# A change to a kernel

A Trainium2 kernel in raw Bass. Each change is traced through the code before it is run; then its result is given, and at the end why.

## The inputs

From the reference program:

~~~python
D_MODEL = 1024
BATCH = 1
SEQ = 1024
DEPTH = 2
DEC_BATCH = 8
DEC_SEQ = 1
PAST_LEN = 1024
PAGE_SIZE = 128
N_MIXERS = 2
N_CONV_LAYERS = (DEPTH + 1) // 2
N_ATTN_LAYERS = DEPTH // 2
CONV_WIDTH = 31
N_HEADS = 16
N_KV_HEADS = 4
HEAD_DIM = D_MODEL // N_HEADS
GROUP = N_HEADS // N_KV_HEADS
ROT_DIM = HEAD_DIM // 4
ROPE_THETA = 500000.0
WINDOW = 128
BLOCK = 128
D_FF = 11 * D_MODEL // 4
FFN_CONV_WIDTH = 3
EPS = 1e-6
kernel_name = "hybrid_conformer_conv_swa_sink_convffn_step"
_drawn_inputs = setup_inputs
def setup_inputs(seed: int = 0) -> dict:
    key = jax.random.key(seed)
    ks = jax.random.split(key, 26)
    def nrm(k, shape, scale=1.0):
        return jax.random.normal(k, shape, jnp.float32) * scale
    buf = min(WINDOW, PAST_LEN)
    qkv_w = (N_HEADS + 2 * N_KV_HEADS) * HEAD_DIM
    return {
        "x_prompt": nrm(ks[0], (BATCH, SEQ, D_MODEL)),
        "x_sample": nrm(ks[1], (DEC_BATCH, DEC_SEQ, D_MODEL)),
        "state_conv": nrm(ks[2], (N_CONV_LAYERS, DEC_BATCH, CONV_WIDTH - 1, D_MODEL), 0.5),
        "cache_k": nrm(ks[3], (N_ATTN_LAYERS, DEC_BATCH, buf, N_KV_HEADS, HEAD_DIM)),
        "cache_v": nrm(ks[4], (N_ATTN_LAYERS, DEC_BATCH, buf, N_KV_HEADS, HEAD_DIM)),
        "state_ffn": nrm(ks[5], (DEPTH, DEC_BATCH, FFN_CONV_WIDTH - 1, D_FF)),
        "norm_mix": 1.0 + nrm(ks[6], (DEPTH, D_MODEL), 0.01),
        "norm_ffn": 1.0 + nrm(ks[7], (DEPTH, D_MODEL), 0.01),
        "norm_final": 1.0 + nrm(ks[8], (D_MODEL,), 0.01),
        "conv_w_pw1": nrm(ks[9], (N_CONV_LAYERS, D_MODEL, 2 * D_MODEL), D_MODEL ** -0.5),
        "conv_b_pw1": nrm(ks[10], (N_CONV_LAYERS, 2 * D_MODEL), 0.01),
        "conv_w_dw": nrm(ks[11], (N_CONV_LAYERS, CONV_WIDTH, D_MODEL), CONV_WIDTH ** -0.5),
        "conv_b_dw": nrm(ks[12], (N_CONV_LAYERS, D_MODEL), 0.01),
        "conv_ln_g": 1.0 + nrm(ks[13], (N_CONV_LAYERS, D_MODEL), 0.01),
        "conv_ln_b": nrm(ks[14], (N_CONV_LAYERS, D_MODEL), 0.01),
        "conv_w_pw2": nrm(ks[15], (N_CONV_LAYERS, D_MODEL, D_MODEL), D_MODEL ** -0.5),
        "conv_b_pw2": nrm(ks[16], (N_CONV_LAYERS, D_MODEL), 0.01),
        "attn_w_qkv": nrm(ks[17], (N_ATTN_LAYERS, D_MODEL, qkv_w), D_MODEL ** -0.5),
        "attn_sinks": nrm(ks[18], (N_ATTN_LAYERS, N_HEADS), 0.5),
        "attn_w_o": nrm(ks[19], (N_ATTN_LAYERS, N_HEADS * HEAD_DIM, D_MODEL), (N_HEADS * HEAD_DIM) ** -0.5),
        "ffn_w_in": nrm(ks[20], (DEPTH, D_MODEL, 2 * D_FF), D_MODEL ** -0.5),
        "ffn_w_dw": nrm(ks[21], (DEPTH, FFN_CONV_WIDTH, D_FF), FFN_CONV_WIDTH ** -0.5),
        "ffn_b_dw": nrm(ks[22], (DEPTH, D_FF), 0.01),
        "ffn_w_down": nrm(ks[23], (DEPTH, D_FF, D_MODEL), D_FF ** -0.5),
    }
def setup_inputs(seed=0):
    import zlib
    import numpy as np
    out = dict(_drawn_inputs(seed))
    spreads = {}
    factors = {'norm_mix': 4.711,
     'norm_ffn': 5.08,
     'norm_final': 34.863,
     'conv_b_pw1': 5.357,
     'conv_b_dw': 4.128,
     'conv_ln_g': 7.02,
     'conv_ln_b': 8.0,
     'conv_b_pw2': 4.699,
     'attn_sinks': 64.0,
     'ffn_b_dw': 8.0}
    for name, (base, spread) in spreads.items():
        noise = np.random.default_rng([zlib.crc32(name.encode()), seed]).standard_normal(out[name].shape)
        drawn = base * np.exp(spread * noise) if base else spread * noise
        out[name] = __import__('jax').numpy.asarray(drawn.astype(out[name].dtype))
    for name, factor in factors.items():
        out[name] = (out[name] * factor).astype(out[name].dtype)
    return out
~~~

## The kernel

This version passes the check below. Parts that the changes do not touch are left out, as marked.

~~~python
from contextlib import ExitStack, contextmanager
import numpy as np
import concourse.bass as bass
from concourse import mybir
F32 = mybir.dt.float32
F32R = mybir.dt.float32r
ALU = mybir.AluOpType
ACT = mybir.ActivationFunctionType
AX = mybir.AxisListType.X
P = 128
D = 1024
KT = D // P
SEQ = 1024
NS = 8
T = SEQ + NS
NCH = 3
CH = T // NCH
BANK = 512
NB = SEQ // P
F = 2816
FT = F // P
# ... lines 22 to 27 stand in the diff
GROUP = 4
# ... lines 29 to 32 left out
EPS = 1e-6
SCALE = HD ** -0.5
# ... lines 35 to 38 left out
R_MIX, R_FFN, R_FIN, R_B1, R_DW, R_BDW, R_LNG, R_LNB, R_B2 = 0, 2, 4, 5, 7, 38, 39, 40, 41
NPAR = 42
FR_W, FR_B, FR_ST, NFR = 0, 3, 4, 20
C_ID, C_ONE, C_PERM, C_SEL = 0, 128, 256, 384
# ... lines 43 to 67 left out
class Count:
    def __init__(self):
        self.n, self.turn = 0, 0
    def up(self):
        self.n += 1
        return 1
    def next(self, by=1):
        self.n += by
        return self.at()
    def at(self, back=0):
        assert self.n - back > 0, "no wait is for less than one signal"
        return self.turn + (self.n - back)
    def due(self, back=0):
        return self.n - back > 0
@contextmanager
def turns(eng, first, last, counts):
    start = {c: c.n for c in counts}
    with eng.Fori(first, last) as i:
        for c, per in counts.items():
            c.turn = (i - first) * per if first else i * per
        yield i
        for c, per in counts.items():
            assert c.n - start[c] == per, (c.n - start[c], per)
    for c, per in counts.items():
        c.turn, c.n = 0, start[c] + per * (last - first)
def build(nc, a):
    ctx = ExitStack()
    with ctx:
        def sb(name, shape, dt=F32, stack=ctx):
            return stack.enter_context(nc.sbuf_tensor(name, shape, dt))
        def sem(name):
            return ctx.enter_context(nc.semaphore(name))
# ... lines 100 to 102 left out
        CST = sb("CST", [P, NCONST])
        PAR = sb("PAR", [P, KT, NPAR])
        FPAR = sb("FPAR", [P, FT, 2 * NFR])
        TOK = sb("TOK", [P, 4, NB + 1])
# ... lines 107 to 112 stand in the diff
            GSPLIT = sb("GSPLIT", [P, 2, WKP], F32R, s)
            sb("skip_tile_4", [P, WKP], F32, s)
            DIAGB = sb("DIAGB", [P, 2, NT - NTA, P], F32R, s)
            sb("skip_tiles_6_8", [P, 4 * WKP - 2 * (NT - NTA) * P], F32, s)
            DIAGA = sb("DIAGA", [P, 2, NTA, P], F32R, s)
        WK = sb("WK", [P, 9, WKP])
        GKEEP = sb("GKEEP", [P, 2, FT, 2 + NS])
        PBLK = sb("PBLK", [P, NS, NS, NH])
        TAPLO = WK[:, 6, 256:256 + KT * NT].rearrange("p (m k) -> p m k", m=KT)
# ... lines 122 to 125 left out
        with ExitStack() as s:
            CONV = sb("CONV", [P, KT, T], F32, s)
# ... lines 128 to 140 left out
        IDR = sb("IDR", [P, P], F32R)
        PS = ctx.enter_context(nc.psum_tensor("PS", [P, 8, BANK], F32))
        IDENT, ONES, PERM = (CST[:, c:c + P] for c in (C_ID, C_ONE, C_PERM))
# ... lines 144 to 151 stand in the diff
            if isinstance(m, int):
                return PAR[:, m, r:r + 1]
            return PAR[:, bass.ds(m, 1), r:r + 1].rearrange("p a b -> p (a b)")
# ... lines 155 to 158 left out
        def tile(t, m, lo=0, hi=T):
            if isinstance(m, int):
                return t[:, m, lo:hi]
            return t[:, bass.ds(m, 1), lo:hi].rearrange("p a b -> p (a b)")
# ... lines 163 to 177 left out
        s_trr = sem("transpose_taken")
        s_mm = sem("dense_done")
        s_pr = sem("dense_taken")
        s_sq = sem("square_ready")
# ... lines 182 to 193 stand in the diff
        s_sig = sem("sigmoid_ready")
# ... lines 195 to 198 left out
        s_gh = sem("glu_hi")
# ... lines 200 to 205 stand in the diff
        s_t2 = sem("last_tap")
# ... lines 207 to 216 left out
        s_qh = sem("q_hi")
# ... lines 218 to 224 left out
        s_ptl = sem("probs_split")
# ... lines 226 to 234 left out
        up = "(k p) n -> p k n"
# ... lines 236 to 241 left out
        acc_marks = []
        GROWS = [WK[:, 6:9, :].rearrange("p a n -> p (a n)"), WK[:, 0:3, :].rearrange("p a n -> p (a n)")]
        LNSQ = [WK[:, 2, 0:T], WK[:, 5, 0:T]]
        UNITS = [(n, p, hf) for n in range(NB) for p in range(2) for hf in range(2)]
# ... lines 246 to 250 left out
        def _(sp):
            ready = Count()
# ... lines 253 to 321 left out
        def _(pool):
            started, ready, hi = Count(), Count(), Count()
            raw = [Count(), Count()]
            def split(slot, per, free):
                pool.wait_ge(s_raw[slot], raw[slot].next(per))
                if free:
                    pool.wait_ge(s_wstart, started.at())
                started.n += 1
                pool.sem_inc(s_go, 1)
                nc.gpsimd.tensor_copy(W[:, slot, 0, :], RAW[:, slot, :]).then_inc(s_hi, hi.up())
                pool.wait_ge(s_hi, hi.at())
                nc.gpsimd.tensor_tensor(W[:, slot, 1, :], RAW[:, slot, :],
                                                  W[:, slot, 0, :].bitcast(F32), ALU.subtract).then_inc(s_w, ready.up())
            def stretch(count, per=32):
                with turns(pool, 0, count // 2, {started: 2, ready: 2, hi: 2, raw[0]: per, raw[1]: per}):
                    split(0, per, True)
                    split(1, per, True)
# ... lines 339 to 345 stand in the diff
            v = nc.vector
# ... lines 347 to 349 left out
            pth, ptl = Count(), Count()
# ... lines 351 to 367 left out
            def q_lo(n, p):
                dve.wait_ge(s_qh, qh.next())
                v.tensor_tensor(QS[:, p, 1, :].rearrange("p (g n) -> p g n", g=GROUP),
                                       QA[:, p, :, n * P:(n + 1) * P],
                                       QS[:, p, 0, :].rearrange("p (g n) -> p g n", g=GROUP).bitcast(F32), ALU.subtract).then_inc(s_qs, qs.up())
            def stats(n, p, hf):
                j = 2 * p + hf
                dve.wait_ge(s_sc, sc.next())
                v.tensor_reduce(SMALL[:, hf, 0, :],
                                            PS[:, 2 * hf:2 * hf + 2, :].rearrange("p a (g n) -> p (a g) n", g=2), AX, ALU.max).then_inc(s_small, small.up())
                dve.wait_ge(s_small, small.at())
                nsink = NSINK[:, j * GROUP:(j + 1) * GROUP]
                v.scalar_tensor_tensor(SMALL[:, hf, 1, :], SMALL[:, hf, 0, :], -SCALE, nsink, ALU.mult, ALU.min).then_inc(s_nm, nm.up())
                dve.wait_ge(s_nm, nm.at())
                v.tensor_tensor(SMALL[:, hf, 2, :], SMALL[:, hf, 1, :], nsink, ALU.subtract).then_inc(s_nm, nm.up())
            def norm(n, p, hf):
# ... lines 384 to 388 left out
                v.tensor_tensor(PX[:, hf], PX[:, hf],
                                       SMALL[:, hf, 0, :].unsqueeze(2).broadcast_to((P, GROUP, 2 * P)), ALU.mult).then_inc(s_pn, pn.up())
            def probs_lo():
                dve.wait_ge(s_pth, pth.next())
# ... lines 393 to 407 stand in the diff
            dve.wait_ge(s_sm, smm.next())
            v.tensor_copy(WK[:, 4:6, 0:D], PS[:, 0:4, :].rearrange("p (a b) n -> p a (b n)", b=2)).then_inc(s_sv, sv.up())
# ... lines 410 to 472 left out
        def _(dve):
            own = Count()
            tr, trr = Count(), Count()
# ... lines 476 to 483 stand in the diff
            def split_lo(m, x, gain=None):
                dve.wait_ge(s_hh, hh.next())
                if gain is None:
                    v.tensor_tensor(htile(1, m), x, htile(0, m).bitcast(F32), ALU.subtract).then_inc(s_h, h.up())
# ... lines 488 to 493 left out
            def add_square(o):
                dve.wait_ge(s_sq, sq.next())
# ... lines 496 to 529 stand in the diff
                x = chunks(tile(X, m))
                if bias is None:
# ... lines 532 to 537 stand in the diff
            v.tensor_copy(FPAR[:, 0:12, :].rearrange("p m r -> p (m r)"), PS[:, 5, 0:12 * 2 * NFR])
            v.tensor_copy(FPAR[:, 12:FT, :].rearrange("p m r -> p (m r)"), PS[:, 6, 0:10 * 2 * NFR])
            v.tensor_copy(X[:, :, SEQ:T], PS[:, 7, 0:KT * NS].rearrange("p (m n) -> p m n", m=KT))
# ... lines 541 to 549 stand in the diff
                    dve.wait_ge(s_tr, tr.next())
                    x = X[:, bass.ds(i * 2 + o, 1), 0:SEQ].rearrange("p a (c n) -> p (a c) n", c=2)
                    v.tensor_copy(x, PS[:, 2 * o:2 * o + 2, :]).then_inc(s_trr, trr.up())
# ... lines 553 to 559 stand in the diff
            dve.wait_ge(s_taphi, 1)
            v.tensor_tensor(TAPLO, PAR[:, :, R_DW + CW - NT:R_DW + CW], TAPHI.bitcast(F32),
                            ALU.subtract).then_inc(s_taplo, 1)
# ... lines 563 to 581 stand in the diff
                                     taps.unsqueeze(1).broadcast_to((P, NS, HIST)), ALU.mult).then_inc(s_v, own.up())
                dve.wait_ge(s_v, own.at())
                v.tensor_reduce(TM[:, 240:248], TM[:, 0:240].rearrange("p (b k) -> p b k", b=NS), AX, ALU.add).then_inc(s_v, own.up())
                dve.wait_ge(s_v, own.at())
                dve.wait_ge(s_glu, glu.at())
                v.scalar_tensor_tensor(TM[:, 248:256], GL[:, HIST + SEQ:WKC], par(i, R_DW + HIST), TM[:, 240:248],
                                            ALU.mult, ALU.add).then_inc(s_v, own.up())
                dve.wait_ge(s_v, own.at())
                dve.wait_ge(s_gh, gh.next())
# ... lines 591 to 630 stand in the diff
                    c = tile(CONV, i * 2 + o)
                    v.tensor_tensor(c, c, RS, ALU.mult).then_inc(s_conv, cen.up())
                for o in range(2):
                    y.n += 1
                    dve.wait_ge(s_hh, hh.next())
# ... lines 636 to 642 left out
            g_, t2, gc, silu, m_, mh, mid = (Count() for _ in range(7))
            silu.n = y.n
# ... lines 645 to 651 stand in the diff
                def gate(s, f, adds=()):
                    dve.wait_ge(s_mm, mm.next())
# ... lines 654 to 698 left out
                acc_marks.append(acc.n)
# ... lines 700 to 706 stand in the diff
            dve.wait_ge(s_tab, 16)
            v.tensor_tensor(COS, COS, RS, ALU.mult).then_inc(s_v, own.up())
            dve.wait_ge(s_v, own.at())
            v.tensor_tensor(SIN, SIN, RS, ALU.mult).then_inc(s_v, own.up())
# ... lines 711 to 749 left out
            with turns(dve, 0, KT // 2, {mm: 2, pr: 2, sq: 2, acc: 2}) as i:
                for o in range(2):
                    x_add(i * 2 + o, o)
# ... lines 753 to 760 stand in the diff
                for part in range(2):
# ... lines 762 to 776 left out
        def _(act):
# ... lines 778 to 787 left out
            hist = a["state_conv"].rearrange("a b k d -> (a b k) d")
# ... lines 789 to 802 left out
            act.dma_start(a["new_conv_sample"][0, :, 0:HIST - 1, :], a["state_conv"][0, :, 1:HIST, :]).then_inc(s_st, 16)
            act.dma_start(a["new_ffn_sample"][:, :, 0, :], a["state_ffn"][:, :, 1, :]).then_inc(s_st, 16)
            for new, old in (("new_k_sample", "cache_k"), ("new_v_sample", "cache_v")):
                act.dma_start(a[new][0, :, 0:WIN - 1].rearrange("b w j d -> b (w j d)"),
# ... lines 807 to 821 stand in the diff
            def residual_squares():
                acc.n += 1
# ... lines 824 to 829 left out
            with turns(act, 0, KT // 2, {trr: 2, acc: 2, sq: 2}) as i:
                for o in range(2):
# ... lines 832 to 838 stand in the diff
                    F_(D_[:, 0, k, :], IDENT, ACT.Identity, scale=par(i, R_DW + CW - NT + first + k))
                    lo = TAPLO[:, bass.ds(i, 1), first + k:first + k + 1].rearrange("p a b -> p (a b)")
                    last = F_(D_[:, 1, k, :], IDENT, ACT.Identity, scale=lo)
                last.then_inc(s_diag, diag.up())
            GL, TG, SIG = (WK[:, k, :] for k in (4, 3, 5))
# ... lines 844 to 848 left out
            def conv_act(i):
                act.wait_ge(s_pr, pr.next(2))
# ... lines 851 to 873 stand in the diff
            with turns(act, 0, KT // 2, {cen: 2, h: 2, hh: 2, y: 2}) as i:
                for o in range(2):
                    act.wait_ge(s_conv, cen.next())
# ... lines 877 to 880 left out
                    F_(htile(0, i * 2 + o), LNSQ[o], ACT.Copy).then_inc(s_hh, hh.up())
            residual_squares()
            t2, gc, silu, m_, mh = (Count() for _ in range(5))
            silu.n = y.n
# ... lines 885 to 891 stand in the diff
                    F_(tile(GKEEP[:, l], f, 0, 2 + NS), GB[:, SEQ:2 + T], ACT.Copy)
                    F_(TT, GB[:, 2:2 + T], ACT.Identity, scale=fpar(f, base + FR_W + 2), bias=fpar(f, base + FR_B)).then_inc(s_t2, t2.up())
                    act.wait_ge(s_gc, gc.next())
                    F_(TT, TT, ACT.Silu).then_inc(s_silu, silu.up())
# ... lines 896 to 908 left out
                    value(1)
# ... lines 910 to 916 stand in the diff
            for p in range(2):
                F_(KR[:, 0, p, P:PADK], WK[:, K_TILE[p], 0:T], ACT.Copy).then_inc(s_kvh, kvh.up())
            F_(IDR[:, :], IDENT, ACT.Copy).then_inc(s_kvh, kvh.up())
# ... lines 920 to 934 left out
            def q_hi(n, p):
                if n > 0:
                    act.wait_ge(s_sc, 4 * (n - 1) + 2 * p + 2)
                F_(QS[:, p, 0, :].rearrange("p (g n) -> p g n", g=GROUP), QA[:, p, :, n * P:(n + 1) * P], ACT.Copy).then_inc(s_qh, qh.up())
            def exps(n, p, hf):
                j = 2 * p + hf
                act.wait_ge(s_nm, nm.next(2))
                for g in range(GROUP):
                    F_(PX[:, hf, g, :], PS[:, 2 * hf + g // 2, (g % 2) * 256:(g % 2 + 1) * 256], ACT.Exp,
                       scale=SCALE, bias=SMALL[:, hf, 1, g:g + 1], accum_out=SMALL[:, hf, 3, g:g + 1])
# ... lines 945 to 957 stand in the diff
                          PS[rows_, 6 + hf, :].rearrange("p (g n) -> p g n", g=GROUP), ACT.Copy).then_inc(s_ov, ov.up())
# ... lines 959 to 970 left out
            xg = Count()
# ... lines 972 to 978 stand in the diff
            act.dma_start(a["new_conv_sample"][0, :, HIST - 1, :], WK[HIST:HIST + NS, 5, 0:D]).then_inc(s_st, 16)
# ... lines 980 to 982 left out
        def attention_pe(pe, transpose, PASSES):
            matmul = nc.tensor.matmul
            kv, qs, sc, ex = Count(), Count(), Count(), Count()
            pn, pt, ptl = Count(), Count(), Count()
# ... lines 987 to 999 left out
            def scores(n, p, hf):
                if hf == 0:
                    pe.wait_ge(s_qs, qs.next())
                if ex.due(1):
                    pe.wait_ge(s_ex, ex.at(1))
                ex.n += 1
                rows = slice(hf * HD, (hf + 1) * HD)
                first = 0 if n == 0 else 1
                for b in range(2):
                    for g in (2 * b, 2 * b + 1):
                        for q, (kp, qp) in enumerate(PASSES):
                            out = PS[:, 2 * hf + b, (g % 2) * 256:(g % 2 + 1) * 256]
                            matmul(out, QS[rows, p, qp, g * P:(g + 1) * P],
                                   KR[rows, kp, p, n * P:n * P + 2 * P],
                                   start=(g % 2 == 0 and q == 0), stop=False, skip_group_check=True)
# ... lines 1015 to 1021 stand in the diff
                ptl.n += 1
                for s in range(2):
# ... lines 1024 to 1044 stand in the diff
            for p in range(2):
                for k in range(NS):
# ... lines 1047 to 1076 left out
        def _(pe):
            tr, trr = Count(), Count()
            mm, pr = Count(), Count()
# ... lines 1080 to 1087 stand in the diff
            def begin_group():
# ... lines 1089 to 1095 stand in the diff
                    if wait_h:
                        pe.wait_ge(s_h, h.next())
                    for q, (wp, hp) in enumerate(PASSES):
                        for c in range(NCH):
                            last = matmul(PS[:, 3 * side + c, 0:CH], W[:, slot, wp, k * P:(k + 1) * P],
                                          H[:, hp, k, c * CH:(c + 1) * CH],
# ... lines 1102 to 1109 stand in the diff
                for m in range(4):
                    begin_group()
                    side = (m + 1) % 2
                    for t in range(2):
                        for q, (wp, hp) in enumerate(PASSES):
                            for c in range(NCH):
                                last = matmul(PS[:, 3 * side + c, 0:CH],
                                              W[:, slot, wp, t * BANK + m * P:t * BANK + (m + 1) * P],
                                              MID[:, t, hp, c * CH:(c + 1) * CH],
                                              start=(t == 0 and q == 0), stop=(t == 1 and q == 2))
# ... lines 1120 to 1139 stand in the diff
            pe.wait_ge(s_const, 16)
# ... lines 1141 to 1156 left out
            for m in range(KT):
                o = m % 2
                pe.wait_ge(s_trr, trr.at(1))
                trr.n += 1
                for b in range(NB):
                    last = transpose(PS[:, 2 * o + b // 4, (b % 4) * P:(b % 4 + 1) * P], XIN[:, b, m * P:(m + 1) * P])
# ... lines 1163 to 1179 stand in the diff
                            col = CW - NT + k + c * BANK
                            last = matmul(PS[:, 6 + c, :], diagonal[:, wp, :], GSPLIT[:, gp, col:col + BANK],
                                          start=(k == 0 and q == 0), stop=(k == NT - 1 and q == 2))
                last.then_inc(s_td, td.up())
# ... lines 1184 to 1186 left out
            with turns(pe, 2, KT, {w: 2, started: 2, mm: 2, pr: 2, gs: 1, diag: 2, td: 1, tt: 1}):
                dense(0, 0)
# ... lines 1189 to 1207 stand in the diff
                    dense(0, 0)
# ... lines 1209 to 1218 left out
            def swap(side, t):
# ... lines 1220 to 1222 left out
                for c in range(NCH):
                    last = matmul(PS[:, 3 * side + c, 0:CH], PERM, WK[:, 1 + t % 2, c * CH:(c + 1) * CH],
# ... lines 1225 to 1233 stand in the diff
                swap(0, t)
                dense(1, t % 2)
# ... lines 1236 to 1238 left out
            dense(0, 0, wait_h=True)
            dense(1, 1)
            with turns(pe, 1, KT // 2, {w: 2, started: 2, mm: 2, pr: 2}):
# ... lines 1242 to 1248 stand in the diff
            last.then_inc(s_tr, tr.up())
            trr.n += 1
# ... lines 1251 to 1294 left out
~~~

## The check

Each version is built for the chip and then run in the instruction-level simulator with its race detector on. The run must end, and the outputs must be finite and agree with the reference within bounds. A version can fail by a data race, a semaphore race, a deadlock, NaN or inf, wrong values, a read of memory that it has not written, or a refusal by the build. The simulator fills memory that was never written with NaN and refuses most reads of bytes that still belong to an earlier tile. The race detector takes semaphore waits and drains, with what follows from them, as order. Queue order serves between TensorE's matmuls and transposes, except in the row-tile case below; on another engine it does not order a compute instruction's write after an earlier compute instruction's read, whatever the distance. It also counts as data races, when nothing orders them, two engines on one PSUM bank and 32-partition quadrant, reads included; two matmuls from different row tiles of one tiling mode into one bank and quadrant; and two Pool instructions in which different Q7 cores both read or both write the same 16 partitions, the cores being counted from each operand's start partition. A wait on an engine's compute instruction covers its earlier compute instructions. Most reads of SBUF or PSUM bytes last written under another tensor's name are refused, padding included.

## Change 1, to the kernel above

~~~diff
--- before.py
+++ after.py
@@ -22,6 +22,7 @@
 CW = 31
 HIST = CW - 1
 NT = 10
+NLATE = 3
 NTA = 7
 K_TILE = (6, 0)
 HD = 64
@@ -107,6 +108,7 @@
         CKEEP = sb("CKEEP", [P, KT, HIST + NS])
         NSINK = sb("NSINK", [P, NH])
         SINKC = sb("SINKC", [NH, 2])
+        EPSC = sb("EPSC", [P, 1])
         SMALL = sb("SMALL", [P, 2, 6, GROUP])
         with ExitStack() as s:
             sb("skip_tiles_0_1", [P, 2, WKP], F32, s)
@@ -144,8 +146,8 @@
         SEL = CST[:, C_SEL:C_SEL + NS]
         RS, ACC = WK[:, 0, 0:T], WK[:, 1, 0:T]
         SQ = [WK[:, 2, 0:T], WK[:, 3, 0:T]]
-        DG = WK[:, 6, 0:T]
         COS, SIN = WK[:, 7, 0:T], WK[:, 8, 0:T]
+        HISTORY = WK[:, 7:9, :].rearrange("p a n -> p (a n)")[:, 0:KT * NS * HIST]
         def chunks(ap):
             return ap.rearrange("p (c n) -> p c n", c=NCH)
         def par(m, r):
@@ -182,12 +184,12 @@
         s_acc = sem("accumulated")
         s_hh = sem("h_hi_ready")
         s_h = sem("h_ready")
-        s_tok = sem("token_sums")
-        s_tokd = sem("token_scalars_dve")
-        s_toka = sem("token_scalars_act")
-        s_dg = sem("diagonal_ready")
+        s_sum = sem("sums_done")
+        s_root = sem("roots_ready")
+        s_rec = sem("token_scale_ready")
         s_bc = sem("broadcast_done")
         s_bcr = sem("broadcast_taken")
+        s_sqd = sem("square_summed")
         s_v = sem("dve_own")
         s_a = sem("act_own")
         s_gate = sem("gate_scaled")
@@ -200,6 +202,8 @@
         s_gs = sem("glu_split")
         s_diag = sem("tap_diagonals_ready")
         s_td = sem("last_taps_done")
+        s_cs = sem("conv_summed")
+        s_rs = sem("layer_norm_scale_ready")
         s_tt = sem("last_taps_taken")
         s_conv = sem("conv_done")
         s_g = sem("gate_rows")
@@ -339,7 +343,26 @@
             split(0, 32, False)
             split(1, 32, True)
             n_ffn = 3 * FT
-            stretch(2 * KT - 2 + KT + n_ffn + 4 + KT)
+            tt, cg = Count(), Count()
+            def add_conv(i):
+                pool.wait_ge(s_tt, tt.next())
+                if tt.n > 1:
+                    pool.wait_ge(s_cs, tt.at(1))
+                nc.gpsimd.tensor_tensor(ACC, ACC, tile(CONV, i), ALU.add).then_inc(s_cs, 1)
+            split(0, 32, True)
+            split(1, 32, True)
+            split(0, 32, True)
+            split(1, 32, True)
+            add_conv(0)
+            with turns(pool, 3, KT, {started: 2, ready: 2, hi: 2, raw[0]: 32, raw[1]: 32, tt: 1}) as i:
+                split(0, 32, True)
+                split(1, 32, True)
+                add_conv(i - 2)
+            split(0, 32, True)
+            split(1, 32, True)
+            add_conv(KT - 2)
+            add_conv(KT - 1)
+            stretch(KT - 2 + n_ffn + 4 + KT)
             stretch(KT, 64)
             stretch(n_ffn)
         def attention_dve(dve):
@@ -393,15 +416,17 @@
                 v.tensor_tensor(PT[:, 1], PS[:, 4:6, :], PT[:, 0].bitcast(F32), ALU.subtract).then_inc(s_ptl, ptl.up())
             q_lo(0, 0)
             stats(*UNITS[0])
+            q_lo(0, 1)
+            stats(*UNITS[1])
             norm(*UNITS[0])
             for u in range(len(UNITS)):
-                if u + 2 < len(UNITS) and UNITS[u + 2][2] == 0:
-                    q_lo(*UNITS[u + 2][:2])
-                if u + 1 < len(UNITS):
-                    stats(*UNITS[u + 1])
-                probs_lo()
                 if u + 1 < len(UNITS):
                     norm(*UNITS[u + 1])
+                if u + 2 < len(UNITS):
+                    stats(*UNITS[u + 2])
+                probs_lo()
+                if u + 4 < len(UNITS) and UNITS[u + 4][2] == 0:
+                    q_lo(*UNITS[u + 4][:2])
             smm, sa = Count(), Count()
             Z = WK[:, 6, :]
             qb = Z[:, 0:256].rearrange("p (a b h) -> p a b h", a=2, b=NS)
@@ -476,8 +501,7 @@
             mm, pr = Count(), Count()
             sq, acc = Count(), Count()
             hh, h = Count(), Count()
-            tok, tokd, toka, dg = Count(), Count(), Count(), Count()
-            bc, bcr = Count(), Count()
+            sums, root, rec, bc, bcr = (Count() for _ in range(5))
             v = nc.vector
             def side(s):
                 return PS[:, 3 * s:3 * s + 3, 0:CH]
@@ -496,34 +520,19 @@
                 dve.wait_ge(s_acc, acc.at())
                 v.tensor_tensor(ACC, ACC, SQ[o], ALU.add).then_inc(s_acc, acc.up())
             def clear_acc():
-                if tok.due():
-                    dve.wait_ge(s_tok, tok.at())
+                if sums.due():
+                    dve.wait_ge(s_sum, sums.at())
                 v.memset(ACC, 0.0).then_inc(s_acc, acc.up())
-            def stat(norm, out):
-                dve.wait_ge(s_tok, tok.next())
-                t = TOK[:, 0, :]
-                v.tensor_scalar(TOK[:, 0, 0:NB], PS[:, 6, 0:NB], 1.0 / D, EPS if norm else 0.0, ALU.mult, ALU.add).then_inc(s_v, own.up())
-                dve.wait_ge(s_v, own.at())
-                i = v.tensor_scalar(TOK[0:NS, 0, NB:NB + 1], PS[0:NS, 6, NB:NB + 1], 1.0 / D, EPS if norm else 0.0,
-                                    ALU.mult, ALU.add)
-                i.then_inc(s_tokd, tokd.up())
-                dve.wait_ge(s_tokd, tokd.at())
-                if norm:
-                    dve.wait_ge(s_toka, toka.next())
-                    t = TOK[:, 2, :]
-                    v.reciprocal(t, TOK[:, 1, :]).then_inc(s_v, own.up())
-                    dve.wait_ge(s_v, own.at())
-                if out is None:
-                    return
-                dgb = DG[:, 0:SEQ].rearrange("p (b n) -> p b n", b=NB)
-                v.tensor_tensor(dgb, IDENT.unsqueeze(1).broadcast_to((P, NB, P)), t[:, 0:NB].unsqueeze(2).broadcast_to((P, NB, P)), ALU.mult).then_inc(s_v, own.up())
-                dve.wait_ge(s_v, own.at())
-                v.tensor_scalar(DG[0:NS, SEQ:T], IDENT[0:NS, 0:NS], t[0:NS, NB:NB + 1], None, ALU.mult).then_inc(s_dg, dg.up())
+            def token_scale():
+                dve.wait_ge(s_root, root.next())
+                v.reciprocal(TOK[:, 2, :], TOK[:, 1, :]).then_inc(s_rec, rec.up())
+            def norm_scale():
+                sums.n += 1
+                token_scale()
                 dve.wait_ge(s_bc, bc.next())
-                v.tensor_copy(out[:, 0:BANK], PS[:, 6, :]).then_inc(s_bcr, bcr.up())
-                v.tensor_copy(out[:, BANK:SEQ], PS[:, 7, :]).then_inc(s_bcr, bcr.up())
+                v.tensor_copy(RS[:, 0:SEQ].rearrange("p (c n) -> p c n", c=2), PS[:, 6:8, :]).then_inc(s_bcr, bcr.up())
                 dve.wait_ge(s_bc, bc.next())
-                v.tensor_copy(out[:, SEQ:T], PS[:, 6, 0:NS]).then_inc(s_bcr, bcr.up())
+                v.tensor_copy(RS[:, SEQ:T], PS[:, 6, 0:NS]).then_inc(s_bcr, bcr.up())
                 dve.wait_ge(s_bcr, bcr.at())
             def x_add(m, s, bias=None):
                 dve.wait_ge(s_mm, mm.next())
@@ -532,6 +541,7 @@
                     v.tensor_tensor(x, side(s), x, ALU.add).then_inc(s_pr, pr.up())
                 else:
                     v.scalar_tensor_tensor(x, side(s), bias, x, ALU.add, ALU.add).then_inc(s_pr, pr.up())
+            v.memset(EPSC[:, :], EPS)
             v.memset(TOK[:, :, :], 1.0).then_inc(s_v, own.up())
             dve.wait_ge(s_v, own.at())
             dve.wait_ge(s_tr, tr.next())
@@ -541,9 +551,7 @@
             v.tensor_scalar(NSINK[:, :], PS[:, 7, 64:64 + NH], -1.0, None, ALU.mult).then_inc(s_acc, acc.up())
             v.tensor_scalar(SINKC[:, 1:2], SINKC[:, 0:1], -1.0, None, ALU.mult)
             v.tensor_copy(PAR[:, :, :].rearrange("p m r -> p (m r)"), PS[:, 0, 0:KT * NPAR]).then_inc(s_trr, trr.up())
-            hst = WK[:, 7:9, 0:960]
-            v.tensor_copy(hst.rearrange("p a (b n) -> p a b n", b=2),
-                                  PS[:, 1:5, 0:480].rearrange("p (a b) n -> p a b n", a=2)).then_inc(s_trr, trr.up())
+            v.tensor_copy(HISTORY.rearrange("p (a n) -> p a n", a=4), PS[:, 1:5, 0:2 * NS * HIST]).then_inc(s_trr, trr.up())
             clear_acc()
             with turns(dve, 0, KT // 2, {tr: 2, trr: 2, sq: 2, acc: 2}) as i:
                 for o in range(2):
@@ -553,7 +561,7 @@
                     add_square(o)
             acc_marks.append(acc.n)
             split_x(R_MIX)
-            stat(True, RS)
+            norm_scale()
             sig, glu, tap0, gh, gs, td, tt = (Count() for _ in range(7))
             GL, TA, TG, SIG, TM = (WK[:, k, :] for k in (4, 2, 3, 5, 6))
             sig.n = tap0.n = 1
@@ -563,19 +571,31 @@
             v.memset(GL[:, 0:HIST], 0.0).then_inc(s_v, own.up())
             dve.wait_ge(s_v, own.at())
             clear_acc()
-            def conv_tile(q, o):
-                i = q * 4 + o
+            def scale_tile():
                 dve.wait_ge(s_mm, mm.next())
                 dve.wait_ge(s_v, own.at())
                 v.tensor_tensor(chunks(TA[:, 0:T]), side(0), chunks(RS), ALU.mult).then_inc(s_pr, pr.up())
                 dve.wait_ge(s_mm, mm.next())
                 dve.wait_ge(s_sig, sig.at())
                 v.tensor_tensor(chunks(TG[:, 0:T]), side(1), chunks(RS), ALU.mult).then_inc(s_pr, pr.up())
+            def conv_taps(i, lo, hi):
+                c = tile(CONV, i, 0, SEQ)
+                for k in range(lo, hi):
+                    v.scalar_tensor_tensor(c, GL[:, k:k + SEQ], par(i, R_DW + k), c, ALU.mult, ALU.add).then_inc(s_v, own.up())
+                    dve.wait_ge(s_v, own.at())
+            def finish_tile(i):
+                conv_taps(i, CW - NT - NLATE, CW - NT)
+                if isinstance(i, int):
+                    c2 = CONV[:, i, 0:SEQ].rearrange("p (c n) -> p c n", c=2)
+                else:
+                    c2 = CONV[:, bass.ds(i, 1), 0:SEQ].rearrange("p a (c n) -> p (a c) n", c=2)
+                v.tensor_tensor(c2, PS[:, 6:8, :], c2, ALU.add).then_inc(s_tt, tt.up())
+            def conv_tile(i):
                 dve.wait_ge(s_sig, sig.next())
                 dve.wait_ge(s_tap0, tap0.at())
                 v.scalar_tensor_tensor(GL[:, HIST:WKC], TA[:, 0:T], par(i, R_B1), SIG[:, 0:T], ALU.add, ALU.mult).then_inc(s_glu, glu.up())
                 n = NS * HIST
-                hist = WK[:, bass.ds(q + 7, 1), o * n:(o + 1) * n].rearrange("p a b -> p (a b)")
+                hist = HISTORY[:, i * n:(i + 1) * n] if isinstance(i, int) else HISTORY[:, bass.ds(i * n, n)]
                 taps = par_taps(i)
                 v.tensor_tensor(TM[:, 0:240].rearrange("p (b k) -> p b k", b=NS),
                                      hist.rearrange("p (b k) -> p b k", b=NS),
@@ -591,40 +611,33 @@
                 v.tensor_tensor(GSPLIT[:, 1, 0:WKC], GL[:, 0:WKC], GSPLIT[:, 0, 0:WKC].bitcast(F32), ALU.subtract).then_inc(s_gs, gs.up())
                 dve.wait_ge(s_tap0, tap0.next())
                 v.tensor_scalar(tile(CONV, i, SEQ, T), TM[:, 248:256], par(i, R_BDW), None, ALU.add).then_inc(s_v, own.up())
-                c = tile(CONV, i, 0, SEQ)
-                for k in range(1, CW - NT):
-                    v.scalar_tensor_tensor(c, GL[:, k:k + SEQ], par(i, R_DW + k), c, ALU.mult, ALU.add).then_inc(s_v, own.up())
-                    dve.wait_ge(s_v, own.at())
-                dve.wait_ge(s_td, td.next())
-                c2 = CONV[:, bass.ds(i, 1), 0:SEQ].rearrange("p a (c n) -> p (a c) n", c=2)
-                v.tensor_tensor(c2, PS[:, 6:8, :], c2, ALU.add).then_inc(s_tt, tt.up())
-                dve.wait_ge(s_tt, tt.at())
-                dve.wait_ge(s_acc, acc.at())
-                v.tensor_tensor(ACC, ACC, tile(CONV, i), ALU.add).then_inc(s_acc, acc.up())
+                conv_taps(i, 1, CW - NT - NLATE)
             def par_taps(i):
                 if isinstance(i, int):
                     return PAR[:, i, R_DW:R_DW + HIST]
                 return PAR[:, bass.ds(i, 1), R_DW:R_DW + HIST].rearrange("p a b -> p (a b)")
-            with turns(dve, 0, KT // 4, {mm: 8, pr: 8, sig: 4, glu: 4, own: 4 * (4 + CW - 1 - NT), tap0: 4, acc: 4,
-                                         gh: 4, gs: 4, td: 4, tt: 4}) as q:
-                for o in range(4):
-                    conv_tile(q, o)
-            acc_marks.append(acc.n)
+            scale_tile()
+            with turns(dve, 0, KT - 1, {mm: 2, pr: 2, sig: 1, glu: 1, own: 4 + CW - 1 - NT, tap0: 1,
+                                        gh: 1, gs: 1, td: 1, tt: 1}) as i:
+                conv_tile(i)
+                dve.wait_ge(s_td, td.next())
+                scale_tile()
+                finish_tile(i)
+            conv_tile(KT - 1)
+            dve.wait_ge(s_td, td.next())
+            finish_tile(KT - 1)
             MU = TG[:, 0:T]
-            stat(False, MU)
-            clear_acc()
+            dve.wait_ge(s_sum, sums.next())
+            v.tensor_scalar(chunks(MU), side(0), 1.0 / D, None, ALU.mult).then_inc(s_v, own.up())
+            dve.wait_ge(s_v, own.at())
             cen = Count()
-            with turns(dve, 0, KT // 2, {cen: 2, sq: 2, acc: 2}) as i:
-                for o in range(2):
-                    c = tile(CONV, i * 2 + o)
-                    v.tensor_tensor(c, c, MU, ALU.subtract).then_inc(s_conv, cen.up())
-                    if o == 1:
-                        for q in range(2):
-                            dve.wait_ge(s_sq, sq.next())
-                            dve.wait_ge(s_acc, acc.at())
-                            v.tensor_tensor(ACC, ACC, LNSQ[q], ALU.add).then_inc(s_acc, acc.up())
-            acc_marks.append(acc.n)
-            stat(True, RS)
+            with turns(dve, 0, KT, {cen: 1}) as i:
+                c = tile(CONV, i)
+                v.tensor_tensor(c, c, MU, ALU.subtract).then_inc(s_conv, cen.up())
+            sq.n += KT
+            dve.wait_ge(s_root, root.next())
+            v.reciprocal(RS, RS).then_inc(s_v, own.up())
+            dve.wait_ge(s_v, own.at())
             y = Count()
             with turns(dve, 0, KT // 2, {cen: 2, y: 2, hh: 2, h: 2}) as i:
                 for o in range(2):
@@ -645,7 +658,7 @@
             GB, TT, MM = WK[:, 4, :], WK[:, 5, 0:T], WK[:, 6, 0:T]
             def ffn(l):
                 split_x(R_FFN + l)
-                stat(True, RS)
+                norm_scale()
                 base = l * NFR
                 v.memset(GB[:, 0:2], 0.0).then_inc(s_v, own.up())
                 dve.wait_ge(s_v, own.at())
@@ -700,7 +713,7 @@
             ffn(0)
             heads = Count()
             split_x(R_MIX + 1)
-            stat(True, RS)
+            norm_scale()
             for j in range(2):
                 dve.wait_ge(s_mm, mm.next())
                 v.tensor_tensor(chunks(WK[:, 4 + j, 0:T]), side(j), chunks(RS), ALU.mult).then_inc(s_pr, pr.up())
@@ -753,8 +766,8 @@
                     add_square(o)
             acc_marks.append(acc.n)
             ffn(1)
-            stat(True, None)
-            dve.wait_ge(s_v, own.at())
+            token_scale()
+            dve.wait_ge(s_rec, rec.at())
             dve.wait_ge(s_tr, tr.next())
             v.tensor_copy(WK[0:HIST + NS, 5, 0:D], PS[0:HIST + NS, 0:2, :].rearrange("p a n -> p (a n)")).then_inc(s_trr, trr.up())
             for l in range(2):
@@ -807,15 +820,17 @@
                               a[old][0, :, 1:WIN].rearrange("b w j d -> b (w j d)")).then_inc(s_st, 16)
             own = Count()
             trr, pr, sq, acc = Count(), Count(), Count(), Count()
-            hh, h, tokd, toka = Count(), Count(), Count(), Count()
+            hh, h, sums, root = Count(), Count(), Count(), Count()
             F_ = sc_.activation
             def square(src, dst, reader_back=1):
                 act.wait_ge(s_acc, acc.at(reader_back))
                 acc.n += 1
                 F_(dst, src, ACT.Square).then_inc(s_sq, sq.up())
-            def root():
-                act.wait_ge(s_tokd, tokd.next())
-                F_(TOK[:, 1, :], TOK[:, 0, :], ACT.Sqrt).then_inc(s_toka, toka.up())
+            def roots():
+                act.wait_ge(s_sum, sums.next())
+                F_(TOK[:, 1, 0:NB], PS[:, 6, 0:NB], ACT.Sqrt, scale=1.0 / D, bias=EPSC[:, :])
+                F_(TOK[0:NS, 1, NB:NB + 1], PS[0:NS, 6, NB:NB + 1], ACT.Sqrt, scale=1.0 / D,
+                   bias=EPSC[0:NS, :]).then_inc(s_root, root.up())
             def split_x(row):
                 with turns(act, 0, KT, {hh: 1}) as m:
                     F_(htile(0, m), tile(X, m), ACT.Identity, scale=par(m, row)).then_inc(s_hh, hh.up())
@@ -832,7 +847,7 @@
                     act.wait_ge(s_trr, trr.next())
                     square(tile(X, i * 2 + o), SQ[o])
             split_x(R_MIX)
-            root()
+            roots()
             sig, glu, tap0, gh, diag, td = (Count() for _ in range(6))
             def diagonals(i, D_, first):
                 for k in range(D_.shape[2]):
@@ -851,23 +866,24 @@
                 F_(SIG[:, 0:T], TG[:, 0:T], ACT.Sigmoid, bias=par(i, R_B1 + 1)).then_inc(s_sig, sig.up())
                 act.wait_ge(s_glu, glu.next())
                 F_(GSPLIT[:, 0, 0:WKC], GL[:, 0:WKC], ACT.Copy).then_inc(s_gh, gh.up())
-                diagonals(i, DIAGB, NTA)
                 F_(tile(CKEEP, i, 0, HIST + NS), GL[:, SEQ:WKC], ACT.Copy)
                 F_(tile(CONV, i, 0, SEQ), GL[:, 0:SEQ], ACT.Identity, scale=par(i, R_DW), bias=par(i, R_BDW)).then_inc(s_tap0, tap0.up())
+                diagonals(i, DIAGB, NTA)
             with turns(act, 0, KT - 1, {pr: 2, sig: 1, glu: 1, tap0: 1, gh: 1, diag: 2, td: 1}) as i:
                 conv_act(i)
                 act.wait_ge(s_td, td.next())
                 diagonals(i + 1, DIAGA, 0)
             conv_act(KT - 1)
-            acc.n += 1 + KT
-            tokd.n += 1
-            cen = Count()
             acc.n += 1
-            with turns(act, 0, KT // 2, {cen: 2, acc: 2, sq: 2}) as i:
-                for o in range(2):
-                    act.wait_ge(s_conv, cen.next())
-                    square(tile(CONV, i * 2 + o), LNSQ[o])
-            root()
+            sums.n += 1
+            cen, sqd = Count(), Count()
+            for m in range(KT):
+                act.wait_ge(s_conv, cen.next())
+                if m >= 2:
+                    act.wait_ge(s_sqd, sqd.next())
+                F_(LNSQ[m % 2], tile(CONV, m), ACT.Square).then_inc(s_sq, sq.up())
+            act.wait_ge(s_sqd, sqd.next(2))
+            F_(chunks(RS), PS[:, 0:3, 0:CH], ACT.Sqrt, scale=1.0 / D, bias=EPSC[:, :]).then_inc(s_root, root.up())
             act.dma_start(WK[:, 7:9, 0:T], a["const_rope"].rearrange("p (a n) -> p a n", a=2)).then_inc(s_tab, 16)
             y = Count()
             h.n = KT
@@ -885,7 +901,7 @@
             GB, TT, MM = WK[:, 4, :], WK[:, 5, 0:T], WK[:, 6, 0:T]
             def ffn(l):
                 split_x(R_FFN + l)
-                root()
+                roots()
                 base = l * NFR
                 def gate(f):
                     act.wait_ge(s_pr, pr.next())
@@ -910,7 +926,7 @@
                 residual_squares()
             ffn(0)
             split_x(R_MIX + 1)
-            root()
+            roots()
             act.wait_ge(s_heads, HEADS)
             act.dma_start(WK[:, 7, 0:D], a["const_mask"]).then_inc(s_tab, 16)
             kvh = Count()
@@ -945,13 +961,15 @@
                 F_(SMALL[:, hf, 4, :], SMALL[:, hf, 2, :], ACT.Exp).then_inc(s_ex, ex.up())
             q_hi(0, 0)
             exps(*UNITS[0])
+            q_hi(0, 1)
+            exps(*UNITS[1])
             for u, (n, p, hf) in enumerate(UNITS):
-                if u + 2 < len(UNITS) and UNITS[u + 2][2] == 0:
-                    q_hi(*UNITS[u + 2][:2])
                 act.wait_ge(s_pt, pt.next())
                 F_(PT[:, 0], PS[:, 4:6, :], ACT.Copy).then_inc(s_pth, pth.up())
-                if u + 1 < len(UNITS):
-                    exps(*UNITS[u + 1])
+                if u + 4 < len(UNITS) and UNITS[u + 4][2] == 0:
+                    q_hi(*UNITS[u + 4][:2])
+                if u + 2 < len(UNITS):
+                    exps(*UNITS[u + 2])
                 act.wait_ge(s_pv, pv.next())
                 rows_ = slice(hf * HD, (hf + 1) * HD)
                 F_(QA[rows_, p, :, n * P:(n + 1) * P],
@@ -972,7 +990,7 @@
             act.wait_ge(s_acc, acc.at())
             for m in range(KT):
                 F_(X[:, m, :], X[:, m, :], ACT.Identity, scale=par(m, R_FIN)).then_inc(s_xg, xg.up())
-            root()
+            roots()
             trr.n = 2 + KT
             act.wait_ge(s_trr, trr.next(5))
             act.dma_start(a["new_conv_prompt"][0, 0], WK[0:HIST, 5, 0:D]).then_inc(s_st, 16)
@@ -1015,7 +1033,7 @@
                     last = matmul(PS[:, 2 * hf + b, :], IDR[:, :], MASK[:, first, :], start=False, stop=True,
                                   skip_group_check=True)
                 last.then_inc(s_sc, sc.up())
-            def heads(n, p, hf):
+            def turn(n, p, hf):
                 pe.wait_ge(s_pn, pn.next())
                 if ptl.due():
                     pe.wait_ge(s_ptl, ptl.at())
@@ -1024,21 +1042,23 @@
                     for g in range(GROUP):
                         last = transpose(PS[:, 4 + s, g * P:(g + 1) * P], PX[:, hf, g, s * P:(s + 1) * P])
                 last.then_inc(s_pt, pt.up())
+            def heads(n, p, hf):
                 if ov.due(1):
                     pe.wait_ge(s_ov, ov.at(1))
                 ov.n += 1
-                if ptl.due():
-                    pe.wait_ge(s_ptl, ptl.at())
+                pe.wait_ge(s_ptl, ptl.at())
                 for s in range(2):
                     vb = VR[:, :, n + s, p * P:(p + 1) * P]
                     for q, (vp, pp) in enumerate(PASSES):
                         last = matmul(PS[:, 6 + hf, :], vb[:, vp, :], PT[:, pp, s, :],
                                       start=(s == 0 and q == 0), stop=(s == 1 and q == 2))
                 last.then_inc(s_pv, pv.up())
-            scores(*UNITS[0])
+            for u in range(3):
+                scores(*UNITS[u])
             for u in range(len(UNITS)):
-                if u + 1 < len(UNITS):
-                    scores(*UNITS[u + 1])
+                turn(*UNITS[u])
+                if u + 3 < len(UNITS):
+                    scores(*UNITS[u + 3])
                 heads(*UNITS[u])
             pe.wait_ge(s_ov, ov.at())
             pe.wait_ge(s_cache, 32)
@@ -1080,8 +1100,7 @@
             w, started = Count(), Count()
             h = Count()
             acc = Count()
-            tok, tokd, dg = Count(), Count(), Count()
-            bc, bcr = Count(), Count()
+            sums, rec, bc, bcr = (Count() for _ in range(4))
             mid = Count()
             matmul = nc.tensor.matmul
             PASSES = ((0, 0), (0, 1), (1, 0))
@@ -1089,7 +1108,7 @@
                 if pr.due(1):
                     pe.wait_ge(s_pr, pr.at(1))
                 pr.n += 1
-            def dense(side, slot, wait_h=False, after=None, hook=None):
+            def dense(side, slot, wait_h=False, hooks={}):
                 pe.wait_ge(s_w, w.next())
                 begin_group()
                 for k in range(KT):
@@ -1102,8 +1121,8 @@
                                           start=(k == 0 and q == 0), stop=(k == KT - 1 and q == 2))
                             if k == 0 and q == 0 and c == 0:
                                 last.then_inc(s_wstart, started.up())
-                    if hook and k == after:
-                        hook()
+                    if k in hooks:
+                        hooks[k]()
                 last.then_inc(s_mm, mm.up())
             def down(slot):
                 pe.wait_ge(s_w, w.next())
@@ -1120,20 +1139,24 @@
                                 if m == 0 and t == 0 and q == 0 and c == 0:
                                     last.then_inc(s_wstart, started.up())
                     last.then_inc(s_mm, mm.up())
-            def token_sums(accs):
-                acc.n = accs
+            def token_sums():
+                acc.n = next(ACCS)
                 pe.wait_ge(s_acc, acc.at())
                 for b in range(NB + 1):
                     n = P if b < NB else NS
                     last = matmul(PS[0:n, 6, b:b + 1], ACC[:, b * P:b * P + n], ONES[:, 0:1], start=True, stop=True)
-                last.then_inc(s_tok, tok.up())
+                last.then_inc(s_sum, sums.up())
             def broadcast():
-                pe.wait_ge(s_dg, dg.next())
-                matmul(PS[:, 6, :], ONES, DG[:, 0:BANK], start=True, stop=True)
-                matmul(PS[:, 7, :], ONES, DG[:, BANK:SEQ], start=True, stop=True).then_inc(s_bc, bc.up())
+                pe.wait_ge(s_rec, rec.next())
+                for b in range(NB):
+                    last = matmul(PS[:, 6 + b // 4, (b % 4) * P:(b % 4 + 1) * P],
+                                  TOK[:, 2, b:b + 1].broadcast_to((P, P)), IDENT, start=True, stop=True)
+                last.then_inc(s_bc, bc.up())
+            def broadcast_samples():
                 pe.wait_ge(s_bcr, bcr.next())
-                matmul(PS[:, 6, 0:NS], ONES[0:NS, :], DG[0:NS, SEQ:T], start=True, stop=True).then_inc(s_bc, bc.up())
-                bcr.n += 2
+                matmul(PS[:, 6, 0:NS], TOK[0:NS, 2, NB:NB + 1].broadcast_to((NS, P)), IDENT[0:NS, 0:NS],
+                       start=True, stop=True).then_inc(s_bc, bc.up())
+                bcr.n += 1
             def transpose(out, in_):
                 n = in_.shape[0]
                 return nc.tensor.transpose(out, in_, IDENT[0:n, 0:n])
@@ -1163,17 +1186,18 @@
                 last.then_inc(s_tr, tr.up())
             pe.wait_ge(s_trr, trr.at())
             ACCS = iter(acc_marks)
-            dense(0, 0, wait_h=True)
-            token_sums(next(ACCS))
-            dense(1, 1, after=3, hook=broadcast)
+            dense(0, 0, wait_h=True, hooks={1: token_sums})
+            dense(1, 1, hooks={1: broadcast, 4: broadcast_samples})
             gs, diag, td, tt = (Count() for _ in range(4))
             def last_taps():
-                pe.wait_ge(s_diag, diag.next(2))
+                pe.wait_ge(s_diag, diag.next())
                 pe.wait_ge(s_gs, gs.next())
                 if tt.due():
                     pe.wait_ge(s_tt, tt.at())
                 tt.n += 1
                 for k in range(NT):
+                    if k == NTA:
+                        pe.wait_ge(s_diag, diag.next())
                     diagonal = DIAGA[:, :, k, :] if k < NTA else DIAGB[:, :, k - NTA, :]
                     for q, (wp, gp) in enumerate(PASSES):
                         for c in range(2):
@@ -1189,19 +1213,26 @@
                 last_taps()
                 dense(1, 1)
             last_taps()
-            token_sums(next(ACCS))
-            broadcast()
-            token_sums(next(ACCS))
-            broadcast()
+            pe.wait_ge(s_cs, KT)
+            for c in range(NCH):
+                last = matmul(PS[:, c, 0:CH], ONES, ACC[:, c * CH:(c + 1) * CH], start=True, stop=True)
+            last.then_inc(s_sum, sums.up())
+            sq, sqd = Count(), Count()
+            sq.n = KT
+            for m in range(KT):
+                pe.wait_ge(s_sq, sq.next())
+                for c in range(NCH):
+                    last = matmul(PS[:, c, 0:CH], ONES, LNSQ[m % 2][:, c * CH:(c + 1) * CH],
+                                  start=(m == 0), stop=(m == KT - 1))
+                last.then_inc(s_sqd, sqd.up())
             dense(0, 0, wait_h=True)
             dense(1, 1)
             with turns(pe, 1, KT // 2, {w: 2, started: 2, mm: 2, pr: 2}):
                 dense(0, 0)
                 dense(1, 1)
             def ffn():
-                dense(0, 0, wait_h=True)
-                token_sums(next(ACCS))
-                dense(1, 1, after=3, hook=broadcast)
+                dense(0, 0, wait_h=True, hooks={1: token_sums})
+                dense(1, 1, hooks={1: broadcast, 4: broadcast_samples})
                 dense(0, 0)
                 dense(1, 1)
                 with turns(pe, 1, FT // 2, {w: 6, started: 6, mm: 12, pr: 12, mid: 2}):
@@ -1225,9 +1256,8 @@
                                   start=True, stop=True)
                 last.then_inc(s_mm, mm.up())
             before = pr.n
-            dense(0, 0, wait_h=True)
-            token_sums(next(ACCS))
-            dense(1, 1, after=3, hook=broadcast)
+            dense(0, 0, wait_h=True, hooks={1: token_sums})
+            dense(1, 1, hooks={1: broadcast, 4: broadcast_samples})
             dense(0, 0)
             dense(1, 1)
             for t in range(KT):
@@ -1242,7 +1272,7 @@
                 dense(0, 0)
                 dense(1, 1)
             ffn()
-            token_sums(next(ACCS))
+            token_sums()
             pe.wait_ge(s_pr, pr.at())
             for m in range(KT):
                 last = transpose(PS[0:HIST + NS, m // 4, (m % 4) * P:(m % 4 + 1) * P], CKEEP[:, m, :])
~~~

### Trace

1. Hunks in order.
 - NLATE = 3; EPSC, a new [P,1] tile.
 - DG (WK[6]) removed; HISTORY is a flat view of WK[7:9].
 - Semaphores s_tok*, s_dg removed; s_sum, s_root, s_rec, s_sqd, s_cs, s_rs added.
 - Pool: `add_conv` sums CONV tiles into ACC, interleaved with `split`; the stretch gets shorter.
 - Attention DVE, ACT and PE: scores run three units ahead, and `turn` is separated from `heads`.
 - DVE: `stat` becomes `token_scale`/`norm_scale`; the conv loop is pipelined with late taps; layer-norm statistics move to PE banks 0-2.
 - ACT: `roots` reads PS bank 6; layer-norm squares are paced by s_sqd and the root goes to RS.
 - PE: `hooks` in `dense`, `broadcast` from TOK, ones-matmuls for the layer norm, s_cs wait.

2. EPSC and TOK. Is EPSC written before `roots` reads it? Its memset precedes the TOK memset, whose s_v is waited on; later s_acc and s_sum order ACT behind it. TOK row 1 beyond NS in column NB keeps 1.0, so the full reciprocal is finite.

3. Broadcast. With lhsT[k,m] = t[k,b] and rhs = IDENT, the output is out[m,n] = t[n,b], as wanted. Bank 6 holds the sums, which ACT reads; `broadcast` waits s_rec, and DVE's reciprocal waited s_root, so PE writes after ACT's read. The Trainium skill's PSUM page says two engines on one bank and quadrant collide; the chain s_sum, s_root, s_rec, s_bc, s_bcr keeps them apart. s_bcr rises 1 (banks 6-7) then 2 (samples) per round; PE waits 1, then adds one to its count, and the next round waits 3. The counts agree.

4. RS rewritten on DVE. Could earlier DVE reads of RS still be open? The s_rec increment covers earlier DVE work, and DVE waits s_bc behind it. That settles it.

5. DVE conv loop. Per trip `own` gets 3 for TM, 1 for the CONV sample column, taps 1..17 (17), late taps 18..20 (3): 24. The constant is 4+31-1-10 = 24. mm 2, pr 2, td 1, tt 1 agree with one `scale_tile` and one `finish_tile`. TA is rewritten after an s_v wait, TG after s_sig. DVE reads banks 6-7 after td; PE's next taps wait tt.

6. Diagonals. ACT now issues DIAGB after tap0; s_diag 2i+1 stands for DIAGA and 2i+2 for DIAGB, and `last_taps` waits them at k=0 and k=NTA=7. ACT reaches the next DIAGB only after td. Ordered.

7. Layer-norm statistics. PE's sums to banks 0-2 come after s_cs; MU is read before s_conv, and the squares follow s_conv through s_sq. ACT's square m waits sqd m-1 for m=2..7, i.e. 1..6, then `next(2)` gives 8. PE sets sq.n = 8, the mix squares. The pw2 `dense` waits s_h, which follows s_root, so bank 0-2 reads are finished. Counts of acc_marks and `token_sums` drop by two on both sides.

8. Attention. `scores(u)` waits ex for unit u-2 before reusing its banks: u=2 waits 1, before any `turn`; `exps` 0 and 1 are issued beforehand. `exps(u+2)` follows pt(u), so PX is free. `heads` waits ptl for its own unit. The interior of `norm` is left out. No circular wait appears from the printed lines.

9. Pool schedule. `split` does `pool.wait_ge(s_wstart, started.at())` and then `started.n += 1`. Numbering splits from 0, split n with free=True waits s_wstart >= n, that is, n dense calls already started.
 - Splits 0,1: the first pair.
 - Four printed splits: 2,3,4,5; then add_conv(0).
 - Loop i=3..7: splits 2i and 2i+1, up to 14,15, with add_conv(1)..add_conv(5).
 - After it: split 16, split 17, then add_conv(6), add_conv(7).
 The total agrees with the old stretch: 2 + 14 + KT becomes 18 + (KT-2). Hence splits 16 and 17 belong to pw2.

10. Can the pairs inside the loop stall? Take i=3. Split 6 waits 6 starts (tile 2's second dense), split 7 waits 7 starts: dense 6, tile 3's first, which needs w for split 6 and s_pr from scale_tile(2), issued in DVE trip 1. Neither depends on add_conv(1). add_conv(1) then waits s_tt 2 (finish_tile(1), DVE trip 1). The first trip and the middle run through. At i=7, split 15 waits 15 starts: dense 14, tile 7's first. It also runs through.

11. The tail: what do split 16 and split 17 wait for? Split 16 waits s_wstart >= 16: dense 15, tile 7's second, has started. PE issues it in the last loop trip, after last_taps(6), so this wait is met. Split 17 waits s_wstart >= 17: the seventeenth dense must have started. PE's pw1 has 2*KT = 16 dense calls: two with hooks, the tile 1 pair in the omitted lines 1184-1186, and 12 in the loop over 2..7. The seventeenth is the pw2 call `dense(0, 0, wait_h=True)`.

12. Where does PE issue that call? After the final `last_taps()` stands `pe.wait_ge(s_cs, KT)`, i.e. 8, then the sum matmuls, the square matmuls, and only then the pw2 dense. s_cs is incremented only by `add_conv`. Before split 17 Pool has done add_conv(0)..(5), so s_cs = 6. Pool's queue, which the Trainium skill's PSUM page calls strict FIFO, holds add_conv(6) and add_conv(7) behind split 17's wait.

13. Does anything else raise s_wstart or s_cs? On printed lines s_wstart comes only from `dense` and `down`, once per call. Were there an extra early increment in an omitted line, split n would be free while dense n-2 still read the same slot, contrary to the use of the guard. The pw2 dense also waits s_h, which needs the layer norm and therefore s_sum from that same point on PE, behind the s_cs wait. PE waits for Pool, Pool waits for PE: a cycle that no timing removes.

14. Weighing. The other places close on their counts and chains. The cycle at the pw1-to-pw2 border is met on every schedule: Pool holds at s_wstart 17 with 16 delivered, PE at s_cs 8 with 6 delivered. DVE waits for s_sum and ACT for s_conv behind it. The forecast is a hang.

Verdict before the run: it deadlocks (chance of passing: 4 in 100).

### Result

The version deadlocked.

~~~text
DeadlockException: Deadlock detected!
simulate(): machine quiescent with 43 timeline(s) still parked — deadlock:
  core 0 I-1130: parked on SemWait { wait: SyncWait { sync_type: semaphore, id: 119, ant_name: Some("sums_done"), wait_mode: sem_ge_imm, wait_value: Some(2), wait_reg: None }, receive_overhead_ns: 7 }
  core 0 I-3027: parked on SemWait { wait: SyncWait { sync_type: semaphore, id: 140, ant_name: Some("conv_done"), wait_mode: sem_ge_imm, wait_value: Some(1), wait_reg: None }, receive_overhead_ns: 8 }
  core 0 I-4768: parked on SemWait { wait: SyncWait { sync_type: semaphore, id: 137, ant_name: Some("conv_summed"), wait_mode: sem_ge_imm, wait_value: Some(8), wait_reg: None }, receive_overhead_ns: 29 }
[cut]
~~~

## Trying a fix

Steps 9 to 13 found it. The PE line is `conv_summed` parked at 8, with six sums delivered; DVE at `sums_done` 2 and ACT at `conv_done` 1 wait behind it. The message is cut before any Pool line. Both `add_conv` calls must precede split 17.

~~~diff
--- before.py
+++ after.py
@@ -360,7 +360,7 @@
                 add_conv(i - 2)
             split(0, 32, True)
-            split(1, 32, True)
             add_conv(KT - 2)
             add_conv(KT - 1)
+            split(1, 32, True)
             stretch(KT - 2 + n_ffn + 4 + KT)
             stretch(KT, 64)
~~~

Split 16 needs 16 starts, all from pw1. The two sums then need `s_tt` 7 and 8, which depend only on pw1 and the last taps, so `s_cs` reaches 8. The pw2 dense finds split 16 ready and gives start 17, which frees split 17. No count changes. The remaining risk lies in what the hang hid: layer-norm buffers sharing `WK`, the attention order and left-out lines. Chance of passing: 77 in 100.

The patched version passed the check.

The run confirms that the reordered Pool queue completes and that the lines behind the hang pass the check; the patched version was not run on a chip. The patch cures the fault by removing the cycle. It gives up no overlap with the two sums, since split 17 could not start before the dense call that follows them. The six delivered sums are counted from the code; the message does not print them.

## Why change 1 failed

The rule comes from the code's waits: on an in-order queue, no job may wait ahead of increments that its own signaller needs first. A chip would hang too, since the Trainium skill's page on debugging hangs names unsatisfiable semaphore waits as a cause. Before the change PE waited at this border on DVE's `s_acc`, through `token_sums`, and not on Pool, so Pool could hold a split there without stopping PE.

The trace in hindsight. Steps 9, 11 and 12 decided it, and they hold.

Step 11 rested on the left-out lines 1184 to 1186 for one pair of dense calls. The loop's six trips and DVE's eight `scale_tile` calls, each of which waits for two `s_mm`, fit that. Step 6 relied on an unseen first DIAGA build, and step 8 on an unseen `norm`. The failing run stopped before attention; the patched version runs those lines without a report, and the trace named no second fault.

To carry over. When new work is put on a queue between waiting jobs, number each job's wait against its signaller's calls, especially at a phase border. Check that no job ahead of the new work waits for a call that itself comes after a wait on that work.
